# A change to a kernel

A Trainium2 kernel in Tile for eight cores. Each change is traced through the code before it is run; then its result is given, and at the end why.

## The inputs

From the reference program:

~~~python
D_MODEL = 1024
BATCH = 1
SEQ = 512
DEPTH = 1
DEC_BATCH = 1
DEC_SEQ = 2048
PAST_LEN = 128
MIX_WIDTH = D_MODEL
FOURIER_WIDTH = D_MODEL // 2
N_FOURIER_GROUPS = 4
FOURIER_GROUP = FOURIER_WIDTH // N_FOURIER_GROUPS
HEAD_DIM = 64
N_HEADS = (MIX_WIDTH - FOURIER_WIDTH) // HEAD_DIM
N_KV_HEADS = 2
Q_PER_KV = N_HEADS // N_KV_HEADS
ATTN_WIDTH = N_HEADS * HEAD_DIM
KV_WIDTH = N_KV_HEADS * HEAD_DIM
IN_WIDTH = FOURIER_WIDTH + ATTN_WIDTH + 2 * KV_WIDTH
WINDOW = 128
BLOCK = 128
D_FF = 4 * D_MODEL
LN_EPS = 1e-5
DEEPNORM_ALPHA = (2.0 * DEPTH) ** 0.25
DEEPNORM_BETA = (8.0 * DEPTH) ** -0.25
NEG_BIG = -1e30
kernel_name = 'hymba_fnet_swa_alibi_deepnorm_encoder'
_drawn_inputs = setup_float32
def setup_float32(seed: int = 0) -> dict:
    key = jax.random.key(0)
    ks = jax.random.split(key, 16)
    f32 = jnp.float32
    nrm = lambda k, shape, s: jax.random.normal(k, shape, f32) * s
    return {
        'x_prompt': nrm(ks[0], (BATCH, SEQ, D_MODEL), 1.0),
        'x_sample': nrm(ks[1], (DEC_BATCH, DEC_SEQ, D_MODEL), 1.0),
        'ln_emb_g': 1.0 + nrm(ks[2], (D_MODEL,), 0.02),
        'ln_emb_b': nrm(ks[3], (D_MODEL,), 0.02),
        'w_in': nrm(ks[4], (DEPTH, D_MODEL, IN_WIDTH), D_MODEL ** -0.5),
        'w_fourier': nrm(ks[5], (DEPTH, N_FOURIER_GROUPS, FOURIER_GROUP, FOURIER_GROUP), FOURIER_GROUP ** -0.5),
        'sink_logits': nrm(ks[6], (DEPTH, N_HEADS), 0.5),
        'w_out': nrm(ks[7], (DEPTH, MIX_WIDTH, D_MODEL), DEEPNORM_BETA * MIX_WIDTH ** -0.5),
        'ln_mix_g': 1.0 + nrm(ks[8], (DEPTH, D_MODEL), 0.02),
        'ln_mix_b': nrm(ks[9], (DEPTH, D_MODEL), 0.02),
        'w_ff1': nrm(ks[10], (DEPTH, D_MODEL, D_FF), D_MODEL ** -0.5),
        'w_ff2': nrm(ks[11], (DEPTH, D_FF, D_MODEL), DEEPNORM_BETA * D_FF ** -0.5),
        'ln_ffn_g': 1.0 + nrm(ks[12], (DEPTH, D_MODEL), 0.02),
        'ln_ffn_b': nrm(ks[13], (DEPTH, D_MODEL), 0.02),
    }
def setup_float32(seed=0):
    import zlib
    import numpy as np
    out = dict(_drawn_inputs(seed))
    spreads = {}
    factors = {'ln_emb_b': 2.796,
     'sink_logits': 8.0,
     'ln_mix_g': 7.653,
     'ln_mix_b': 7.287,
     'ln_ffn_g': 8.284,
     'ln_ffn_b': 7.924}
    for name, (base, spread) in spreads.items():
        noise = np.random.default_rng([zlib.crc32(name.encode()), seed]).standard_normal(out[name].shape)
        drawn = base * np.exp(spread * noise) if base else spread * noise
        out[name] = __import__('jax').numpy.asarray(drawn.astype(out[name].dtype))
    for name, factor in factors.items():
        out[name] = (out[name] * factor).astype(out[name].dtype)
    return out
def setup_inputs():
    return {k: jnp.asarray(v).astype(jnp.bfloat16) for k, v in setup_float32(0).items()}
~~~

## The kernel

This version passes the check below. Lines that stand in the diff are not repeated here, as marked.

~~~python
import ml_dtypes
import numpy as np
import concourse.bass as bass
import concourse.tile as tile
from concourse import mybir
from concourse.expressions import smax, smin
from concourse.libnrt import (
    PhysicalAddress,
    get_dma_mask_from_physical,
    logical_to_physical_core_id,
)
BF = mybir.dt.bfloat16
F32 = mybir.dt.float32
ALU = mybir.AluOpType
ACTF = mybir.ActivationFunctionType
AX = mybir.AxisListType
GROUPS = [list(range(8))]
ALPHA = 2.0 ** 0.25
EPS = 1e-5
MASK = -2.56e32
CORES = ("core_a", "core_b", "hbm")
def input_shard_spec():
    return {
        "x_sample": (None, CORES, None),
        "x_prompt": (None, CORES, None),
    }
def _tables():
    bf = ml_dtypes.bfloat16
    c = np.arange(128)
    ang = 2 * np.pi * np.outer(c, c) / 128
    C, S = np.cos(ang), np.sin(ang)
    chan = np.zeros((8, 128, 2, 2, 128))
    for r in range(8):
        a, b = r >> 2, (r >> 1) & 1
        phi = (-1.0) ** a * (1j ** b)
        chan[r, :, 0, 0], chan[r, :, 0, 1] = C, S
        chan[r, :, 1, 0] = phi.real * C - phi.imag * S
        chan[r, :, 1, 1] = phi.real * S + phi.imag * C
    seq = np.zeros((2, 128, 2, 2, 4, 512))
    seqp = np.zeros((2, 64, 2, 4, 256))
    for sh in range(2):
        for kk in range(2):
            s = 4 * np.arange(512) + 2 * kk + sh
            for j in range(4):
                th = 2 * np.pi * (np.outer(128 * j + np.arange(128), s) % 2048) / 2048
                seq[sh, :, kk, 0, j] = np.cos(th) / 512
                seq[sh, :, kk, 1, j] = -np.sin(th) / 512
        s = 2 * np.arange(256) + sh
        for j in range(4):
            th = 2 * np.pi * (np.outer(64 * j + np.arange(64), s) % 512) / 512 - (np.pi / 2) * (j >> 1) * sh
            seqp[sh, :, 0, j] = np.cos(th) / 256
            seqp[sh, :, 1, j] = -np.sin(th) / 256
    dist = np.zeros((8, 2, 64, 5, 320))
    for r in range(8):
        for s in range(5):
            if s < 4:
                q = 256 * r + 64 * s + np.arange(64)
                k = 256 * r + 64 * (s - 2) + np.arange(320)
                n = 2048
            else:
                q = 64 * r + np.arange(64)
                k = 64 * min(max(r - 2, 0), 3) + np.arange(320)
                n = 512
            rel = np.abs(k[None, :] - q[:, None])
            ok = (rel <= 128) & (k >= 0)[None, :] & (k < n)[None, :]
            dist[r, :, :, s] = np.where(ok, -rel, MASK)
    diag = np.zeros((128, 5, 128))
    diag[:, 0] = np.eye(128)
    isl = np.zeros((128, 4))
    for i in range(4):
        slope = np.repeat([2.0 ** -(i + 1), 2.0 ** -(i + 5)], 64)
        diag[:, 1 + i] = np.diag(slope)
        isl[:, i] = 1.0 / slope
# ... lines 74 to 80 stand in the diff
    chan_d, seq_d, seqp_d, dist_d, diag_d, isl_d, pair_d = [
        nc.inline_tensor(t, name=f"tab{i}") for i, t in enumerate(_tables())]
    pid_sp = nc.sync.partition_id()
    pid_v = nc.vector.partition_id()
    prev_v = nc.vector.snap(smax(pid_v, 1) - 1)
    next_v = nc.vector.snap(smin(pid_v + 1, 7))
    win_v = nc.vector.snap(smin(smax(pid_v, 2) - 2, 3))
    sh_sp = nc.sync.snap(pid_sp % 2)
    def load(out, in_):
        return nc.sync.dma_start(out=out, in_=in_)
    def bcast(v, n, p=128):
        return bass.AP(tensor=v.tensor, offset=v.offset, ap=[[0, p], [1, n]])
    xs, xp = ins["x_sample"][0], ins["x_prompt"][0]
    w_in, w_out, w_f = ins["w_in"][0], ins["w_out"][0], ins["w_fourier"][0]
    w_ff1, w_ff2 = ins["w_ff1"][0], ins["w_ff2"][0]
    def vec(name):
        v = ins[name]
# ... lines 98 to 104 stand in the diff
    def rtile(t):
        return small.tile([128, NC[t]], F32, name="r", tag="r" if t < 2 else "rp", bufs=2)
    def ps1(shape, dt, name):
        return psum.tile(shape, dt, name=name, tag="b1", bufs=8)
    x0 = [per.tile([128, NC[t]], BF, name=f"x0_{t}", tag=f"x0_{t}") for t in range(3)]
    x1 = [per.tile([128, NC[t]], BF, name=f"x1_{t}") for t in range(3)]
    def vec_tiles(nm, tag):
        return (per.tile([128, 2, 1024], BF, name=f"v{nm}", tag=f"v{tag}"),
                per.tile([128, 2, 512], BF, name=f"w{nm}", tag=f"w{tag}"))
    def load_vec(tiles, nm):
        for i, gb in enumerate("gb"):
            v = vec(f"ln_{nm}_{gb}")
            load(tiles[0][:, i, :], bcast(v, 1024))
            for c in range(2):
                load(tiles[1][64 * c:64 * c + 64, i, :], bcast(v[512 * c:512 * c + 512], 512, 64))
# ... lines 120 to 126 stand in the diff
    x1T = per.tile([128, 8, 320], BF, name="x1T")
    wo = per.tile([128, 8, 1024], BF, name="wo", tag="wo")
    ff1 = [per.tile([128, 8, 1024], BF, name="ff10", tag="ff10")]
    order = tc.manual_schedule(engines={mybir.EngineType.PE, mybir.EngineType.Activation, mybir.EngineType.DVE,
                                        mybir.EngineType.SP, mybir.EngineType.Pool})
    order.__enter__()
    early = tc.alloc_tile_pool(name="early", bufs=1)
    def et(shape, name, dt=BF, tag=None, bufs=None):
        kw = {} if bufs is None else {"bufs": bufs}
        return early.tile(shape, dt, name=name, tag=tag or name, **kw)
    xin = et([128, 2560], "xin")
    x0T = et([128, 8, 320], "x0T")
    win = et([128, 8, 1280], "win")
    chan = et([128, 2, 2, 128], "chan")
    wf = et([128, 4, 128], "wf")
    seq = et([128, 2, 2, 4, 512], "seq")
    seqp = et([64, 2, 4, 256], "seqp")
    dist = et([128, 5, 320], "dist")
    isl = et([128, 4], "isl")
    sinkb = et([128, 4], "sinkb")
    skc = et([128, 4], "skc")
    warm = et([128, 512], "warm", tag="ha")
# ... lines 149 to 159 stand in the diff
    nc.gpsimd.memset(qbd[:].bitcast(mybir.dt.uint32), 0)
    nc.gpsimd.memset(VP[64:128, 2, :], 0.0)
    dummy = small.tile([128, 1], F32, name="dummy")
    nc.scalar.activation(dummy[:], epst[:], ACTF.Sqrt)
    xv = [xin[:, 0:1024], xin[:, 1024:2048], xin[:, 2048:2560]]
    load(xv[0], xs[0:128, :])
    load(xv[1], xs[128:256, :])
    for c in range(2):
        load(xv[2][64 * c:64 * c + 64, :], xp[:, 512 * c:512 * c + 512])
# ... lines 169 to 175 stand in the diff
    load(chan[:].rearrange("p a b c -> p (a b c)"), chan_d[bass.ds(pid_sp, 1)].rearrange("o p f -> p (o f)"))
    load(wf[:], w_f.rearrange("g c d -> c g d"))
    load(win[:, :, 256:512], wv[:, :, 256:512])
# ... lines 179 to 187 stand in the diff
        for c in range(nch):
            nc.vector.bn_stats(st[:, c, :], src[:, 512 * c:512 * c + 512])
        return st
    def aggr(st):
# ... lines 192 to 213 stand in the diff
        for e in range(2):
            tp = ps1([128, nb, 128], BF, "tp")
            for b in range(nb):
                c0 = 128 * (nb * e + b)
                nc.tensor.transpose(tp[:, b, :], src[:, c0:c0 + 128], diag[:, 0, :])
            tps.append(tp)
        return tps
    def evac_scaled(tps, t, dst, base, engines="da"):
        for e in range(2):
            for k in range(4):
                if t < 2:
                    kk, i = 4 * e + k, tps[e][:, k, :]
                else:
                    kk, i = 2 * e + k % 2 + 4 * (k // 2), tps[e][:, k % 2, 64 * (k // 2):64 * (k // 2) + 64]
                g, bb = gbT[:, base + kk:base + kk + 1], gbT[:, base + 8 + kk:base + 9 + kk]
                o = dst[:, kk, COL[t]:COL[t] + NT[t]]
                if engines[e] == "d":
                    nc.vector.tensor_scalar(o, i, g, bb, ALU.mult, ALU.add)
                else:
                    nc.scalar.activation(o, i, ACTF.Identity, bias=bb, scale=g)
    def affine_pool(x, t, vt):
        v = vt[0] if t < 2 else vt[1]
        nc.gpsimd.tensor_tensor(x[:], x[:], v[:, 0, :], ALU.mult)
        nc.gpsimd.tensor_tensor(x[:], x[:], v[:, 1, :], ALU.add)
    junk = small.tile([128, 1024], BF, name="junk", tag="y")
    s1 = small.tile([128, 2], F32, name="s1")
    nc.scalar.activation(junk[:], xv[1], ACTF.Identity, scale=1.0 / 1024, accum_out=s1[:, 0:1])
    mv0 = aggr(stats(xv[0], 1024))
    stp = stats(xv[2], 512)
    rs0 = std(mv0[:, 1:2])
    nc.scalar.activation(junk[:], xv[1], ACTF.Square, scale=1.0 / 32, accum_out=s1[:, 1:2])
    normalize(x0[0][:], xv[0], mv0[:, 0:1], rs0)
    mvp = aggr(stp)
    pg = ps1([128, 32], BF, "pg")
    nc.tensor.transpose(pg[:], gbr[:], diag[0:32, 0, 0:32])
    nc.scalar.copy(gbT[:], pg[:])
    nv1 = small.tile([128, 1], F32, name="nv1")
    nc.vector.scalar_tensor_tensor(nv1[:], s1[:, 0:1], s1[:, 0:1], s1[:, 1:2], ALU.mult, ALU.subtract)
# ... lines 252 to 262 stand in the diff
    kvm = et([128, 704], "kvm")
    for t in range(3):
        p = ps1([128, 128], F32, "pv")
        for k in range(8):
            if t < 2:
                nc.tensor.matmul(p[:], x0T[:, k, COL[t]:COL[t] + 128], win[:, k, 1152:1280],
# ... lines 269 to 277 stand in the diff
        for k in range(8):
# ... lines 279 to 296 stand in the diff
            p = ps1([128, 512], F32, "pm")
            nc.tensor.matmul(p[:], chan[:, sh, ab, :], wf[:].rearrange("p g d -> p (g d)"), start=True, stop=True)
            (nc.vector.tensor_copy if ab else nc.scalar.copy)(
                mb[:, sh, :, ab, :], p[:].rearrange("p (g d) -> p g d", g=4))
    uT = et([128, 4, 320], "uT")
# ... lines 302 to 308 stand in the diff
        for sh in range(2):
            for gp in range(2):
                p = ps1([128, 2, 256], F32, "pab")
                for g in range(2):
                    nc.tensor.matmul(p[0:n, g, :], uT[:, 2 * gp + g, COL[t]:COL[t] + n],
# ... lines 314 to 347 stand in the diff
            for a in range(2):
                c0 = 512 + 256 * a + 64 * i
                nc.tensor.matmul(p[64 * a:64 * a + 64], win[:, k, c0:c0 + 64], x0T[:, k, :],
                                 start=(k == 0), stop=(k == 7))
# ... lines 352 to 357 stand in the diff
    Pb = [et([128, 4, 448], f"Pb{i}", tag=f"P{i}") for i in range(2)]
    nc.gpsimd.memset(Pb[0][:, :, 384:448], 0.0)
# ... lines 360 to 367 stand in the diff
        sm, ngm = sms[s]
        p = ps1([128, 512], F32, "psc")
        kk = KWf[:, 64 * s:64 * s + 320] if s < 4 else KPf
        sc = 321 if odd else 0
        nc.tensor.matmul(p[:, 1:321], diag[:, 1 + i, :], dist[:, s, :], start=True, stop=False,
# ... lines 373 to 379 stand in the diff
        nc.scalar.activation(Pb[odd][:, i, d0:d0 + 321], p[:, rng], ACTF.Exp, bias=ngm[:, i:i + 1],
                             accum_out=sm[:, i:i + 1])
    def T(s, h):
        odd = s % 2
        tp = ps1([128, 2, 3, 128], BF, "ptp")
        for u in range(2):
            for b in range(3):
                c0 = 128 * b + (0 if odd else 64)
                nc.tensor.transpose(tp[:, u, b, :], Pb[odd][:, 2 * h + u, c0:c0 + 128], diag[:, 0, :])
        PT[s, h] = et([128, 2, 3, 128], "PT", bufs=3)
        (nc.scalar.copy if h == 0 else nc.vector.tensor_copy)(PT[s, h][:], tp[:])
    obs = {}
    def PV(s, h):
        if h == 0:
            po[s] = ps1([128, 4, 128], F32, "po")
        for u in range(2):
            for b in range(3):
                vv = VW[:, s // 2 + b, :] if s < 4 else VP[:, b, :]
                nc.tensor.matmul(po[s][:, 2 * h + u, :], PT[s, h][:, u, b, :], vv,
                                 start=(b == 0), stop=(b == 2), skip_group_check=True)
        if h == 1:
            sm = sms[s][0]
            nc.vector.reciprocal(sm[:], sm[:])
            ob = obs[s] = et([128, 4, 64], "ob", bufs=2)
            for a in range(2):
                rr = slice(64 * a, 64 * a + 64)
                nc.vector.tensor_tensor(ob[rr], po[s][rr, :, rr], sm[rr].unsqueeze(2).to_broadcast([64, 4, 64]),
                                        ALU.mult)
    def O(s):
        ob = obs[s]
        tp = ps1([128, 2, 128], BF, "obt")
# ... lines 411 to 430 stand in the diff
            for j in range(4):
                for ab in range(2):
                    nc.tensor.matmul(p[:], Y[:, kk, j, 128 * ab:128 * ab + 128], seq[:, kk, ab, j, :],
                                     start=(j == 0 and ab == 0), stop=(j == 3 and ab == 1))
            nc.scalar.copy(os_[:, :, :, :, kk], p[:].rearrange("p (s j m) -> p s j m", s=8, j=2))
        else:
            p = ps1([128, 256], F32, "pfp")
            for j in range(4):
                for ab in range(2):
                    nc.tensor.matmul(p[:], YP[:, j, 128 * ab:128 * ab + 128], seqp[:, ab, j, :],
                                     start=(j == 0 and ab == 0), stop=(j == 3 and ab == 1))
            nc.vector.tensor_copy(op_[:], p[:].rearrange("p (s m) -> p s m", s=8))
    wov = w_out.rearrange("(k p) f -> p k f", p=128)
    f1v = w_ff1.rearrange("(k p) f -> p k f", p=128)
    def load_ff1(c):
        for q in range(4):
            load(ff1[c][:, :, 256 * q:256 * q + 256], f1v[:, :, 1024 * c + 256 * q:1024 * c + 256 * q + 256])
    def a2a2():
# ... lines 449 to 457 stand in the diff
            load(wo[:, 2 * q:2 * q + 2, :], wov[:, 2 * q:2 * q + 2, :])
# ... lines 459 to 473 stand in the diff
        st = small.tile([128, nch, 6], F32, name="st", tag=f"st{nch}")
        for half in range(nch):
            p = ps1([128, 512], F32, "pwo")
            for k in [4, 5, 6, 7, 0, 1, 2, 3]:
                lhsT = (ha[:, k - 4] if k >= 4 else hn[:, k])[:, COL[t]:COL[t] + NT[t]]
                for c in ([half] if t < 2 else [0, 1]):
                    o = p[:] if t < 2 else p[64 * c:64 * c + 64, :]
# ... lines 481 to 491 stand in the diff
                S(n)
        if j == 0:
            F2(0)
            F2(1)
# ... lines 496 to 518 stand in the diff
    ff1 += [late.tile([128, 8, 1024], BF, name=f"ff1{c}", tag=f"ff1{c}") for c in range(1, 4)]
    for c in range(1, 4):
        load_ff1(c)
    ff2 = late.tile([128, 32, 1024], BF, name="ff2")
# ... lines 523 to 528 stand in the diff
    def ffn1(f, lo, hi):
        p = ps1([128, hi - lo], F32, "pff")
        for k in range(8):
            nc.tensor.matmul(p[:], ff1[f // 8][:, k, 128 * (f % 8):128 * (f % 8) + 128], x1T[:, k, lo:hi],
                             start=(k == 0), stop=(k == 7))
# ... lines 534 to 561 stand in the diff
        for arm in tc.SwitchCoreId([mybir.EngineType.Pool], n=512):
            rank = arm.logical % 8
            base = arm.logical - rank
            me = arm.pa.phys
            phys = [logical_to_physical_core_id(base + k, arm.node_id_4 & 1, trn_type="TRN2") for k in range(8)]
            if rank:
                pa = PhysicalAddress.from_phys(phys[0])
                cc.remote_dma(recv[:, rank - 1], y, remote_sem=sem, pid=pa.pnc, routing_id=pa.rid,
                              dma_engine_mask=get_dma_mask_from_physical(me, phys[0]))
            else:
# ... lines 572 to 612 stand in the diff
            p = ps1([128, 512], F32, "pf2")
            cs = slice(512 * c, 512 * c + 512)
            for k in range(32):
# ... lines 616 to 651 stand in the diff
    small.release()
    per.release()
~~~

## The check

Each version is built for the chip and then run in the instruction-level simulator with its race detector on. The run must end, and the outputs must be finite and agree with the reference within bounds. A version can fail by a data race, a semaphore race, a deadlock, NaN or inf, wrong values, a read of memory that it has not written, or a refusal by the build. The simulator fills memory that was never written with NaN and refuses most reads of bytes that still belong to an earlier tile. Tile gives a tile its slot at its first write; tiles of one tag take their slots in the order in which the code first writes them, while other ready work may be reordered; a deadlock over slots is found when the kernel is built.

## Change 1, to the kernel above

~~~diff
--- before.py
+++ after.py
@@ -74,7 +74,8 @@
     tabs = [np.ascontiguousarray(t.astype(np.float32).astype(bf)) for t in
             (chan.reshape(8, 128, 512), seq.reshape(2, 128, 8192), seqp.reshape(2, 64, 2048),
              dist.reshape(8, 128, 1600), diag.reshape(128, 640), isl)]
-    pair = 0.5 * (np.arange(128)[:, None] % 64 == np.arange(128)[None, :] % 64)
+    i = np.arange(128)
+    pair = np.concatenate([-1.0 / (128 // m) * (i[:, None] % m == i[None, :] % m) for m in (64, 32)], axis=1)
     return tabs + [np.ascontiguousarray(pair.astype(np.float32))]
 def kernel(tc, ins, outs):
     nc = tc.nc
@@ -98,7 +99,8 @@
         return v[:] if len(v.shape) == 1 else v[0]
     NT = [128, 128, 64]
     NC = [1024, 1024, 512]
-    COL = [0, 128, 256]
+    COL = [0, 192, 128]
+    SLOT = [0, 1, 3, 4, 2]
     per = tc.alloc_tile_pool(name="per", bufs=1)
     small = tc.alloc_tile_pool(name="small", bufs=2)
     psum = tc.alloc_tile_pool(name="psum", bufs=1, space=bass.MemoryType.PSUM)
@@ -120,7 +122,7 @@
     vec_e = vec_tiles("e", "e")
     vec_m = vec_tiles("m", "m")
     diag = per.tile([128, 5, 128], BF, name="diag")
-    pair = per.tile([128, 128], F32, name="pair")
+    pair = per.tile([128, 2, 128], F32, name="pair")
     gbr = per.tile([32, 128], BF, name="gbr")
     gbT = per.tile([128, 32], F32, name="gbT")
     epst = per.tile([128, 1], F32, name="epst")
@@ -149,11 +151,11 @@
     qbd = et([128, 4, 5, 128], "qbd")
     VP = et([128, 3, 128], "VP")
     KV = et([128, 8, 704], "KV")
-    X = et([128, 8, 2, 256], "X")
+    X = et([128, 2, 8, 256], "X")
     XP = et([64, 8, 256], "XP")
     hf = et([128, 2, 8, 64], "hf")
     hfp = et([128, 8, 32], "hfp")
-    cc_ctx = tc.collective(replica_groups=GROUPS, shared_outs=[KV[:], X[:], XP[:], hf[:], hfp[:]], sems=3)
+    cc_ctx = tc.collective(replica_groups=GROUPS, shared_outs=[KV[:], X[:], XP[:], hf[:], hfp[:]], sems=5)
     cc = cc_ctx.__enter__()
     nc.vector.memset(warm[:], 0.0)
     nc.vector.memset(epst[:], EPS)
@@ -169,7 +171,7 @@
     load(diag[:].rearrange("p a b -> p (a b)"), diag_d[:, :])
     for i, nm in enumerate(["ln_emb_g", "ln_emb_b", "ln_mix_g", "ln_mix_b"]):
         load(gbr[8 * i:8 * i + 8, :], vec(nm).rearrange("(k p) -> k p", p=128))
-    load(pair[:], pair_d[:, :])
+    load(pair[:].rearrange("p a b -> p (a b)"), pair_d[:, :])
     wv = w_in.rearrange("(k p) f -> p k f", p=128)
     load(win[:, :, 1024:1280], wv[:, :, 1024:1280])
     load(win[:, :, 0:256], wv[:, :, 0:256])
@@ -179,9 +181,11 @@
     load(isl[:], isl_d[:, :])
     for a in range(2):
         load(sinkb[64 * a:64 * a + 64, :], bcast(ins["sink_logits"][0][4 * a:4 * a + 4], 4, 64))
-    for _ in range(10):
-        p = ps1([128, 512], F32, "pwarm")
-        nc.tensor.matmul(p[:], warm[:, 0:128], warm[:], start=True, stop=True)
+    def warm_up(n):
+        for _ in range(n):
+            p = ps1([128, 512], F32, "pwarm")
+            nc.tensor.matmul(p[:], warm[:, 0:128], warm[:], start=True, stop=True)
+    warm_up(12)
     def stats(src, ncol):
         nch = ncol // 512
         st = small.tile([128, nch, 6], F32, name="st", tag=f"st{nch}")
@@ -192,22 +196,24 @@
         mv = small.tile([128, 2], F32, name="mv")
         nc.vector.bn_aggr(mv[:], st[:].rearrange("p a b -> p (a b)"))
         return mv
-    def combine(mv):
+    def combine(mv, which=0, fill=None):
+        nc.vector.scalar_tensor_tensor(mv[:, 1:2], mv[:, 0:1], mv[:, 0:1], mv[:, 1:2], ALU.mult, ALU.add)
         pp = ps1([128, 2], F32, "pstat")
-        nc.tensor.matmul(pp[:], pair[:], mv[:], start=True, stop=True)
-        mu = small.tile([128, 2], F32, name="mu")
-        nc.vector.tensor_copy(mu[:], pp[:])
-        d = small.tile([128, 1], F32, name="dl")
-        nc.vector.tensor_tensor(d[:], mv[:, 0:1], mu[:, 0:1], ALU.subtract)
-        nc.vector.scalar_tensor_tensor(mv[:, 1:2], d[:], d[:], mu[:, 1:2], ALU.mult, ALU.add)
-        return mu[:, 0:1], mv[:, 1:2]
+        nc.tensor.matmul(pp[:], pair[:, which, :], mv[:], start=True, stop=True)
+        if fill is not None:
+            fill()
+        nm = small.tile([128, 2], F32, name="nm")
+        nc.vector.tensor_copy(nm[:], pp[:])
+        nv = small.tile([128, 1], F32, name="nv")
+        nc.vector.scalar_tensor_tensor(nv[:], nm[:, 0:1], nm[:, 0:1], nm[:, 1:2], ALU.mult, ALU.add)
+        return nm[:, 0:1], nv[:]
     def std(var, scale=1.0):
         rs = small.tile([128, 1], F32, name="rs", bufs=4)
         nc.scalar.activation(rs[:], var, ACTF.Sqrt, bias=epst[:], scale=scale)
         return rs
-    def normalize(out, src, mu, rs):
+    def normalize(out, src, mu, rs, neg=False):
         nc.vector.reciprocal(rs[:], rs[:])
-        nc.vector.tensor_scalar(out, src, mu, rs[:], ALU.subtract, ALU.mult)
+        nc.vector.tensor_scalar(out, src, mu, rs[:], ALU.add if neg else ALU.subtract, ALU.mult)
     def transposes(src, t):
         nb = NC[t] // 256
         tps = []
@@ -252,11 +258,13 @@
     rs1 = std(nv1[:], -1.0)
     tp0 = transposes(x0[0], 0)
     mup, varp = combine(mvp)
-    rsp = std(varp)
+    warm_up(3)
+    rsp = std(varp, -1.0)
     normalize(x0[1][:], xv[1], s1[:, 0:1], rs1)
     tp1 = transposes(x0[1], 1)
+    warm_up(3)
     evac_scaled(tp0, 0, x0T, 0)
-    normalize(x0[2][:], xv[2], mup, rsp)
+    normalize(x0[2][:], xv[2], mup, rsp, neg=True)
     tpp = transposes(x0[2], 2)
     evac_scaled(tp1, 1, x0T, 0)
     evac_scaled(tpp, 2, x0T, 0)
@@ -269,9 +277,9 @@
                                  start=(k == 0), stop=(k == 7))
             else:
                 for c in range(2):
-                    nc.tensor.matmul(p[64 * c:64 * c + 64], x0T[:, k, 256:320], win[:, k, 1152:1280],
+                    nc.tensor.matmul(p[64 * c:64 * c + 64], x0T[:, k, 128:192], win[:, k, 1152:1280],
                                      start=(k == 0), stop=(k == 7))
-        c0 = [256, 384, 576][t]
+        c0 = [320, 448, 576][t]
         nc.scalar.copy(kvm[:, c0:c0 + 128], p[:])
     def proj(c0):
         p = ps1([128, 320], F32, "pj")
@@ -279,18 +287,17 @@
             nc.tensor.matmul(p[:], win[:, k, c0:c0 + 128], x0T[:, k, :], start=(k == 0), stop=(k == 7))
         return p
     p = proj(1024)
-    nc.vector.tensor_copy(kvm[:, 0:256], p[:, 0:256])
-    nc.vector.tensor_copy(kvm[:, 512:576], p[:, 256:320])
+    nc.vector.tensor_copy(kvm[:, 0:320], p[:])
+    sv = seq[:].rearrange("p a b c d -> p (a b c d)")
+    def load_seq(q):
+        load(sv[:, q * 2048:(q + 1) * 2048],
+             seq_d[bass.ds(sh_sp, 1)].rearrange("o p f -> p (o f)")[:, q * 2048:(q + 1) * 2048])
+    load_seq(0)
     inc_kv = cc.remote_dma_broadcast_einops(KV[:], kvm[:], remote_sem=cc.sems[0], repeat="R p f -> S p R f")
-    sv = seq[:].rearrange("p a b c d -> p (a b c d)")
     nc.gpsimd.memset(win[0:1, 0:1, 512:514], 0.0)
     load(win[:, :, 512:768], wv[:, :, 512:768])
     load(win[:, :, 768:1024], wv[:, :, 768:1024])
     load(dist[:].rearrange("p a b -> p (a b)"), dist_d[bass.ds(pid_sp, 1)].rearrange("o p f -> p (o f)"))
-    def load_seq(q):
-        load(sv[:, q * 2048:(q + 1) * 2048],
-             seq_d[bass.ds(sh_sp, 1)].rearrange("o p f -> p (o f)")[:, q * 2048:(q + 1) * 2048])
-    load_seq(0)
     mb = et([128, 2, 4, 2, 128], "mb")
     for sh in range(2):
         for ab in range(2):
@@ -302,7 +309,7 @@
     for g in range(4):
         p = proj(128 * g)
         (nc.vector.tensor_copy if g % 2 else nc.scalar.copy)(uT[:, g, :], p[:])
-    zs = et([128, 8, 2, 256], "zs", tag="P0")
+    zs = et([128, 2, 8, 256], "zs", tag="P0")
     zp = et([64, 8, 256], "zp", tag="P1")
     for t in range(3):
         n = NT[t]
@@ -314,34 +321,49 @@
                                      mb[:, sh, 2 * gp + g].rearrange("p a d -> p (a d)"),
                                      start=(g == 0), stop=True, skip_group_check=True)
                 if t < 2:
-                    dst = zs[:].rearrange("p (g h) j f -> p g h j f", h=2)[:, 2 * gp:2 * gp + 2, sh, t, :]
+                    dst = zs[:, t].rearrange("p (g h) f -> p g h f", h=2)[:, 2 * gp:2 * gp + 2, sh, :]
                 else:
                     dst = zp[:].rearrange("p (g h) f -> p g h f", h=2)[:, 2 * gp:2 * gp + 2, sh, :]
                 (nc.vector.tensor_copy if gp == 0 else nc.scalar.copy)(dst, p[0:n])
     cc.wait_inc(cc.sems[0], inc_kv, acquire=[KV[:]])
-    inc_x = cc.remote_dma_broadcast_einops(
-        X[:].rearrange("p r j f -> p r (j f)"), zs[:].rearrange("p r j f -> p r (j f)"),
-        remote_sem=cc.sems[1], rearrange="R p S f -> S p R f")
-    inc_x += cc.remote_dma_broadcast_einops(XP[:], zp[:], remote_sem=cc.sems[1], rearrange="R p S f -> S p R f")
+    inc_x = []
+    for j in range(2):
+        inc_x.append(cc.remote_dma_broadcast_einops(X[:, j], zs[:, j], remote_sem=cc.sems[1 + j],
+                                                    rearrange="R p S f -> S p R f"))
+    inc_xp = cc.remote_dma_broadcast_einops(XP[:], zp[:], remote_sem=cc.sems[3], rearrange="R p S f -> S p R f")
     nc.gpsimd.memset(sv[0:1, 2048:2050], 0.0)
     load_seq(1)
     load_seq(2)
     load_seq(3)
     load(seqp[:].rearrange("p a b c -> p (a b c)"), seqp_d[bass.ds(sh_sp, 1)].rearrange("o p f -> p (o f)"))
     load_vec(vec_e, "emb")
-    cc.wait_inc(cc.sems[1], inc_x, acquire=[X[:], XP[:]])
+    for j in range(2):
+        cc.wait_inc(cc.sems[1 + j], inc_x[j], acquire=[X[:, j]])
+    cc.wait_inc(cc.sems[3], inc_xp, acquire=[XP[:]])
     KW = et([128, 4, 128], "KW")
     VW = et([128, 4, 128], "VW")
     KP = et([128, 5, 64], "KP")
-    nc.vector.tensor_copy(KW[:, 1:3, :].rearrange("p a b -> p (a b)"), kvm[:, 0:256])
-    nc.vector.tensor_copy(KW[:, 0:1, :], KV[:, bass.ds(prev_v, 1), 128:256])
+    nc.vector.tensor_copy(KW[:, 0:1, :], KV[:, bass.ds(prev_v, 1), 192:320])
+    nc.vector.tensor_copy(KW[:, 1, :], kvm[:, 0:128])
+    nc.vector.tensor_copy(KW[:, 2, :], kvm[:, 192:320])
     nc.vector.tensor_copy(KW[:, 3:4, :], KV[:, bass.ds(next_v, 1), 0:128])
-    nc.vector.tensor_copy(VW[:, 1:3, :].rearrange("p a b -> p (a b)"), kvm[:, 256:512])
-    nc.vector.tensor_copy(VW[:, 0:1, :], KV[:, bass.ds(prev_v, 1), 384:512])
-    nc.vector.tensor_copy(VW[:, 3:4, :], KV[:, bass.ds(next_v, 1), 256:384])
-    nc.vector.tensor_copy(KP[:], KV[:, bass.ds(win_v, 5), 512:576])
+    nc.vector.tensor_copy(VW[:, 0:1, :], KV[:, bass.ds(prev_v, 1), 448:576])
+    nc.vector.tensor_copy(VW[:, 1:3, :].rearrange("p a b -> p (a b)"), kvm[:, 320:576])
+    nc.vector.tensor_copy(VW[:, 3:4, :], KV[:, bass.ds(next_v, 1), 320:448])
+    nc.vector.tensor_copy(KP[:], KV[:, bass.ds(win_v, 5), 128:192])
     nc.vector.tensor_copy(VP[0:64, :, :], KV[0:64, bass.ds(win_v, 5), 576:704][:, 0:5:2, :])
     nc.vector.tensor_copy(VP[64:128, 0:2, :], KV[64:128, bass.ds(win_v, 5), 576:704][:, 1:5:2, :])
+    Y = et([128, 2, 4, 256], "Y", tag="mb")
+    YP = et([64, 4, 256], "YP", tag="uT")
+    V = et([128, 8, 256], "V", tag="xin")
+    def fold(j):
+        if j == 2:
+            nc.vector.tensor_tensor(YP[:], XP[:, 0:4], XP[:, 4:8], ALU.add)
+            return
+        Vj = V[:, j::2]
+        nc.vector.tensor_tensor(Vj, X[:, j, 0:4], X[:, j, 4:8], ALU.add)
+        nc.vector.tensor_tensor(Y[:, 0, j::2], V[:, j:4:2], V[:, 4 + j::2], ALU.add)
+        nc.vector.tensor_tensor(Y[:, 1, j::2], V[:, j:4:2], V[:, 4 + j::2], ALU.subtract)
     for i in range(4):
         p = ps1([128, 320], F32, "pq")
         for k in range(8):
@@ -352,6 +374,8 @@
         pv = p[:].rearrange("p (s q) -> p s q", s=5)
         nc.scalar.activation(qbd[0:64, i, :, 0:64], pv[0:64], ACTF.Copy, scale=0.125)
         nc.vector.tensor_scalar(qbd[64:128, i, :, 64:128], pv[64:128], 0.125, None, ALU.mult)
+        if i:
+            fold(i - 1)
     nc.vector.tensor_tensor(skc[:], sinkb[:], isl[:], ALU.mult)
     KWf = KW[:].rearrange("p a b -> p (a b)")
     KPf = KP[:].rearrange("p a b -> p (a b)")
@@ -360,8 +384,9 @@
     nc.gpsimd.memset(Pb[1][:, :, 0:64], 0.0)
     ha = et([128, 4, 320], "ha")
     sms, PT, po, sps = {}, {}, {}, {}
+    SEQ = [4, 0, 1, 2, 3]
     def S(n):
-        s, i = n // 4, n % 4
+        s, i = SEQ[n // 4], n % 4
         odd = s % 2
         if i == 0:
             sms[s] = (small.tile([128, 4], F32, name="sm"), small.tile([128, 4], F32, name="ngm"))
@@ -373,7 +398,7 @@
                          skip_group_check=True)
         nc.tensor.matmul(p[:, sc:sc + 1], diag[:, 1 + i, :], skc[:, i:i + 1], start=False, stop=False,
                          skip_group_check=True)
-        nc.tensor.matmul(p[:, 1:321], qbd[:, i, s, :], kk, start=False, stop=True, skip_group_check=True)
+        nc.tensor.matmul(p[:, 1:321], qbd[:, i, SLOT[s], :], kk, start=False, stop=True, skip_group_check=True)
         rng = slice(odd, odd + 321)
         nc.vector.tensor_reduce(ngm[:, i:i + 1], p[:, rng], AX.X, ALU.max, negate=True)
         d0 = 64 if odd else 63
@@ -411,20 +436,11 @@
         for ip in range(2):
             nc.tensor.transpose(tp[:, ip, :], ob[:, 2 * ip:2 * ip + 2, :].rearrange("p a b -> p (a b)"),
                                 diag[:, 0, :])
-        nc.scalar.copy(ha[:, :, 64 * s:64 * s + 64].rearrange("p (a i) q -> p i a q", a=2),
+        nc.scalar.copy(ha[:, :, 64 * SLOT[s]:64 * SLOT[s] + 64].rearrange("p (a i) q -> p i a q", a=2),
                        tp[:].rearrange("p i (a q) -> p i a q", a=2))
-    Y = et([128, 2, 4, 256], "Y", tag="mb")
-    YP = et([64, 4, 256], "YP", tag="uT")
     os_ = et([128, 8, 2, 32, 2], "os")
     op_ = et([128, 8, 32], "op", tag="wf")
     hn = et([128, 4, 320], "hn")
-    def fold():
-        V = et([128, 8, 256], "V", tag="xin")
-        Xf = X[:].rearrange("p r j f -> p (r j) f")
-        nc.vector.tensor_tensor(V[:], Xf[:, 0:8, :], Xf[:, 8:16, :], ALU.add)
-        nc.vector.tensor_tensor(Y[:, 0], V[:, 0:4], V[:, 4:8], ALU.add)
-        nc.vector.tensor_tensor(Y[:, 1], V[:, 0:4], V[:, 4:8], ALU.subtract)
-        nc.vector.tensor_tensor(YP[:], XP[:, 0:4], XP[:, 4:8], ALU.add)
     def F2(kk):
         if kk < 2:
             p = ps1([128, 512], F32, "pf")
@@ -449,9 +465,9 @@
         osv = os_[:].rearrange("p s j m k -> p s j (m k)")
         inc = 0
         for j in range(2):
-            inc += cc.remote_dma_broadcast_einops(hf[:, j], osv[:, :, j], remote_sem=cc.sems[2],
+            inc += cc.remote_dma_broadcast_einops(hf[:, j], osv[:, :, j], remote_sem=cc.sems[4],
                                                   rearrange="R p S f -> S p R f")
-        inc += cc.remote_dma_broadcast_einops(hfp[:], op_[:], remote_sem=cc.sems[2],
+        inc += cc.remote_dma_broadcast_einops(hfp[:], op_[:], remote_sem=cc.sems[4],
                                               rearrange="R p S f -> S p R f")
         nc.gpsimd.memset(wo[0:1, 0:1, 0:2], 0.0)
         for q in [2, 3, 0, 1]:
@@ -459,15 +475,15 @@
         load_ff1(0)
         load_vec(vec_m, "mix")
         affine_pool(x0[0], 0, vec_e)
-        cc.wait_inc(cc.sems[2], inc, acquire=[hf[:], hfp[:]])
+        cc.wait_inc(cc.sems[4], inc, acquire=[hf[:], hfp[:]])
         for j in range(2):
-            nc.gpsimd.tensor_copy(hn[:, :, 128 * j:128 * j + 128].rearrange("p g (u h) -> p g u h", h=2),
+            nc.gpsimd.tensor_copy(hn[:, :, 192 * j:192 * j + 128].rearrange("p g (u h) -> p g u h", h=2),
                                   hf[:, j].rearrange("p (g h) u -> p g u h", h=2))
-        nc.gpsimd.tensor_copy(hn[:, :, 256:320].rearrange("p g (u h) -> p g u h", h=2),
+        nc.gpsimd.tensor_copy(hn[:, :, 128:192].rearrange("p g (u h) -> p g u h", h=2),
                               hfp[:].rearrange("p (g h) u -> p g u h", h=2))
         affine_pool(x0[1], 1, vec_e)
         affine_pool(x0[2], 2, vec_e)
-    def w_out_ln(t):
+    def w_out_ln(t, hooks=None):
         r = rtile(t)
         ps = []
         nch = NC[t] // 512
@@ -481,11 +497,12 @@
                     nc.tensor.matmul(o, lhsT, wo[:, k, 512 * c:512 * c + 512], start=(k == 4), stop=(k == 3),
                                      skip_group_check=True)
             cs = slice(512 * half, 512 * half + 512)
+            if hooks:
+                hooks[half]()
             nc.vector.scalar_tensor_tensor(r[:, cs], x0[t][:, cs], ALPHA, p[:], ALU.mult, ALU.add)
             nc.vector.bn_stats(st[:, half, :], r[:, cs])
         return r, aggr(st)
-    units = [(s, h) for s in range(5) for h in range(2)]
-    fold()
+    units = [(s, h) for s in SEQ for h in range(2)]
     for j in range(-1, 11):
         for n in (2 * j + 2, 2 * j + 3):
             if n < 20:
@@ -496,23 +513,26 @@
             F2(2)
             a2a2()
         if j >= 3 and j % 2 == 1:
-            O((j - 3) // 2)
+            O(SEQ[(j - 3) // 2])
         if 0 <= j < 10:
             T(*units[j])
         if j == 9:
-            r0, mv0 = w_out_ln(0)
+            rp, mvp = w_out_ln(2)
         if j >= 1:
             PV(*units[j - 1])
     nc.scalar.activation(dummy[:], epst[:], ACTF.Sqrt)
+    mup, varp = combine(mvp)
+    rsp = std(varp, -1.0)
+    r0, mv0 = w_out_ln(0)
+    normalize(x1[2][:], rp[:], mup, rsp, neg=True)
     rs0 = std(mv0[:, 1:2])
     normalize(x1[0][:], r0[:], mv0[:, 0:1], rs0)
-    O(4)
-    r1, mv1 = w_out_ln(1)
-    tp0 = transposes(x1[0], 0)
-    evac_scaled(tp0, 0, x1T, 16, "aa")
+    O(3)
+    tpp = transposes(x1[2], 2)
+    r1, mv1 = w_out_ln(1, [lambda: evac_scaled(tpp, 2, x1T, 16, "aa"),
+                           lambda: evac_scaled(transposes(x1[0], 0), 0, x1T, 16)])
     rs1 = std(mv1[:, 1:2])
     normalize(x1[1][:], r1[:], mv1[:, 0:1], rs1)
-    rp, mvp = w_out_ln(2)
     cc_ctx.__exit__(None, None, None)
     early.release()
     late = tc.alloc_tile_pool(name="late", bufs=1, reuse_waits="tile")
@@ -523,6 +543,10 @@
     hT = per.tile([128, 32, 320], BF, name="hT", tag="wo")
     vec_f = vec_tiles("f", "e")
     load_vec(vec_f, "ffn")
+    vec_q = per.tile([128, 2, 256], BF, name="vec_q", tag="wm_q")
+    for i, gb in enumerate("gb"):
+        for c in range(4):
+            load(vec_q[32 * c:32 * c + 32, i, :], bcast(vec(f"ln_ffn_{gb}")[256 * c:256 * c + 256], 256, 32))
     f2v = w_ff2.rearrange("(k p) f -> p k f", p=128)
     for q in range(16):
         load(ff2[:, 2 * q:2 * q + 2, :], f2v[:, 2 * q:2 * q + 2, :])
@@ -534,28 +558,26 @@
         rl = small.tile([128, 320], BF, name="rl", bufs=3)
         nc.scalar.activation(rl[:, lo:hi], p[:], ACTF.Relu)
         nc.vector.tensor_tensor(hT[:, f, lo:hi], rl[:, lo:hi], rl[:, lo:hi], ALU.mult)
-    for f in range(3):
-        ffn1(f, 0, 128)
+    for f in range(6):
+        ffn1(f, 0, 192)
     tp1 = transposes(x1[1], 1)
-    mup, varp = combine(mvp)
-    rsp = std(varp)
     evac_scaled(tp1, 1, x1T, 16)
-    normalize(x1[2][:], rp[:], mup, rsp)
-    for f in range(3, 6):
-        ffn1(f, 0, 128)
-    tpp = transposes(x1[2], 2)
-    evac_scaled(tpp, 2, x1T, 16)
     for f in range(6, 8):
-        ffn1(f, 0, 128)
+        ffn1(f, 0, 192)
     for t in range(3):
         affine_pool(x1[t], t, vec_m)
     xrt = per.tile([128, 2, 512], BF, name="xrt", tag="x0_0")
-    xr = [xrt[:, 0, :], xrt[:, 1, :], x1[2]]
+    xqt = per.tile([128, 2, 256], BF, name="xqt", tag="x0_2")
+    xr = [xrt[:, 0, :], xrt[:, 1, :], xqt[:, 0, :], xqt[:, 1, :]]
     for i in range(2):
         for c in range(2):
             load(xr[i][64 * c:64 * c + 64, :], x1[1][64 * i:64 * i + 64, 512 * c:512 * c + 512])
+    for i in range(2):
+        for c in range(4):
+            p0 = 64 * (c // 2) + 32 * i
+            load(xr[2 + i][32 * c:32 * c + 32, :], x1[2][p0:p0 + 32, 256 * (c % 2):256 * (c % 2) + 256])
     for f in range(8):
-        ffn1(f, 128, 320)
+        ffn1(f, 192, 320)
     for f in range(8, 32):
         ffn1(f, 0, 320)
     def gather(cc, sem, y, recv):
@@ -572,41 +594,56 @@
                 cc.wait_entry_barrier(synchronizes=[recv[:]])
                 tot = sum(bin(get_dma_mask_from_physical(phys[k], me)).count("1") for k in range(1, 8))
                 cc.wait_inc(sem, tot, acquire=[recv[:]])
+    CW = [1024, 512, 512, 256, 256]
+    CT = [128, 64, 64, 32, 32]
+    C0 = [0, 192, 256, 128, 160]
     recvs = []
-    for t in range(4):
-        recv = (per if t == 0 else late).tile([128, 7, 512 if t else 1024], BF, name=f"recv{t}", tag=f"ff1{t}")
+    for n in range(5):
+        recv = (per if n == 0 else late).tile([128, 7, CW[n]], BF, name=f"recv{n}", tag=f"ff1{n}")
         nc.gpsimd.memset(recv[:].bitcast(mybir.dt.uint32), 0)
         recvs.append(recv)
-    def ffn2_part(n, p, ks, cs=slice(0, 512)):
-        w = cs.stop - cs.start
+    def ffn2_part(n, p, ks):
+        m, w = CT[n], CW[n]
         for k in ks:
-            for c in range(2):
-                rhs = ff2[:, k, 512 * c + cs.start:512 * c + cs.stop]
-                nc.tensor.matmul(p[64 * c:64 * c + 64, cs], hT[:, k, 64 + 64 * n:128 + 64 * n], rhs,
+            for c in range(128 // m):
+                nc.tensor.matmul(p[m * c:m * c + m, :], hT[:, k, C0[n]:C0[n] + m], ff2[:, k, w * c:w * c + w],
                                  start=(k == 0), stop=(k == 31), skip_group_check=True)
-    def finish(n, r, mu, rs):
-        nco = 512 if n else 1024
-        y = small.tile([128, nco], BF, name="y", tag="yp" if n else "y")
-        vv = vec_f[1] if n else vec_f[0]
-        normalize(y[:], r[:], mu, rs)
-        nc.vector.tensor_tensor(y[:], y[:], vv[:, 0, :], ALU.mult)
-        nc.vector.tensor_tensor(y[:], y[:], vv[:, 1, :], ALU.add)
+    def send(n, y):
         recv = recvs[n]
         gather(cc, cc.sems[n], y[:], recv)
         if n == 0:
             ov = outs[1][0].rearrange("(r j p) d -> j p r d", r=8, j=2)[0]
             load(ov[:, 0, :], y[:])
             load(ov[:, 1:8, :], recv[:])
+            return
+        m = CT[n]
+        if n < 3:
+            ov = outs[1][0].rearrange("(r j k) (c d) -> j c k r d", r=8, j=4, c=2)[n + 1]
         else:
-            if n < 3:
-                ov = outs[1][0].rearrange("(r j k) (c d) -> j c k r d", r=8, j=4, c=2)[n + 1]
-            else:
-                ov = outs[0][0].rearrange("(r k) (c d) -> c k r d", r=8, c=2)
-            for c in range(2):
-                load(ov[c][:, 0, :], y[64 * c:64 * c + 64])
-            for c in range(2):
-                load(ov[c][:, 1:8, :], recv[64 * c:64 * c + 64])
-    with tc.collective(replica_groups=GROUPS, shared_outs=[v[:] for v in recvs], sems=4) as cc:
+            ov = outs[0][0].rearrange("(r j k) (c d) -> j c k r d", r=8, j=2, c=4)[n - 3]
+        nc_ = 128 // m
+        for c in range(nc_):
+            load(ov[c][:, 0, :], y[m * c:m * c + m])
+        for c in range(nc_):
+            (nc.sync if c % 2 else nc.scalar).dma_start(out=ov[c][:, 1:8, :], in_=recv[m * c:m * c + m])
+    def finish0(r, mv):
+        y = small.tile([128, 1024], BF, name="y", tag="y")
+        normalize(y[:], r[:], mv[:, 0:1], std(mv[:, 1:2]))
+        nc.vector.tensor_tensor(y[:], y[:], vec_f[0][:, 0, :], ALU.mult)
+        nc.vector.tensor_tensor(y[:], y[:], vec_f[0][:, 1, :], ALU.add)
+        send(0, y)
+    def finish(n, r, mv):
+        w = CW[n]
+        vv = vec_f[1] if n < 3 else vec_q
+        g, b = vv[:, 0, :], vv[:, 1, :]
+        nmu, nvar = combine(mv, 0 if n < 3 else 1, lambda: nc.vector.tensor_tensor(r[:], r[:], g, ALU.mult))
+        rs = std(nvar, -1.0)
+        nc.vector.scalar_tensor_tensor(r[:], g, nmu, r[:], ALU.mult, ALU.add)
+        nc.vector.reciprocal(rs[:], rs[:])
+        y = small.tile([128, w], BF, name="y", tag=f"y{w}")
+        nc.vector.scalar_tensor_tensor(y[:], r[:], rs[:], b, ALU.mult, ALU.add)
+        send(n, y)
+    with tc.collective(replica_groups=GROUPS, shared_outs=[v[:] for v in recvs], sems=5) as cc:
         r = rtile(0)
         st = small.tile([128, 2, 6], F32, name="stf")
         for c in range(2):
@@ -616,36 +653,21 @@
                 nc.tensor.matmul(p[:], hT[:, k, 0:128], ff2[:, k, cs], start=(k == 0), stop=(k == 31))
             nc.vector.scalar_tensor_tensor(r[:, cs], x1[0][:, cs], ALPHA, p[:], ALU.mult, ALU.add)
             nc.vector.bn_stats(st[:, c, :], r[:, cs])
-        mv = aggr(st)
-        rs = std(mv[:, 1:2])
-        finish(0, r, mv[:, 0:1], rs)
+        finish0(r, aggr(st))
         prev = None
-        for n in range(1, 4):
-            p = ps1([128, 512], F32, "pf2h")
-            r = small.tile([128, 512], F32, name="rp", tag="rp", bufs=2)
-            if n < 3:
-                ffn2_part(n, p, range(8))
-            else:
-                ffn2_part(n, p, range(16), slice(0, 256))
+        for n in range(1, 5):
+            w = CW[n]
+            p = ps1([128, w], F32, "pf2h")
+            r = small.tile([128, w], F32, name="rp", tag=f"rp{w}" if w < 512 else "rp", bufs=2)
+            ffn2_part(n, p, range(12))
             if prev is not None:
-                mu, var = combine(prev[1])
-                finish(n - 1, prev[0], mu, std(var))
-            if n < 3:
-                ffn2_part(n, p, range(8, 32))
-                nc.vector.scalar_tensor_tensor(r[:], xr[n - 1][:], ALPHA, p[:], ALU.mult, ALU.add)
-                st = stats(r, 512)
-            else:
-                ffn2_part(n, p, range(16, 32), slice(0, 256))
-                st = small.tile([128, 2, 6], F32, name="stf")
-                for hh in range(2):
-                    cs = slice(256 * hh, 256 * hh + 256)
-                    if hh:
-                        ffn2_part(n, p, range(32), cs)
-                    nc.vector.scalar_tensor_tensor(r[:, cs], xr[n - 1][:, cs], ALPHA, p[:, cs], ALU.mult, ALU.add)
-                    nc.vector.bn_stats(st[:, hh, :], r[:, cs])
-            prev = (r, aggr(st))
-        mu, var = combine(prev[1])
-        finish(3, prev[0], mu, std(var))
+                finish(*prev)
+            ffn2_part(n, p, range(12, 32))
+            nc.vector.scalar_tensor_tensor(r[:], xr[n - 1], ALPHA, p[:], ALU.mult, ALU.add)
+            st = small.tile([128, 1, 6], F32, name="st", tag="st1")
+            nc.vector.bn_stats(st[:, 0, :], r[:])
+            prev = (n, r, aggr(st))
+        finish(*prev)
     order.__exit__(None, None, None)
     late.release()
     psum.release()
~~~

### Trace

1. Hunks, in order.
- Tables: `pair` becomes [128,256] with values -1/2 (mod 64) and -1/4 (mod 32).
- `COL` = [0,192,128], new `SLOT`: token columns are sample0 0:128, prompt 128:192, sample1 192:320.
- `pair` tile [128,2,128], with its load.
- `X`, `zs` become [128,2,8,256]; the first collective has 5 semaphores.
- `warm_up` 12+3+3 on PSUM tag `b1`.
- `combine` returns negated mean and negated variance; `normalize(neg)`.
- `kvm` layout, `load_seq(0)` moved ahead of the KV broadcast.
- Three exchanges on sems 1, 2, 3; hf on sem 4; new KW/VW/KP offsets.
- `Y`, `YP`, `V` (tags mb, uT, xin); `fold(j)` inside the q loop.
- `SEQ` order, `SLOT` in `S` and `O`, `hn` columns.
- `w_out_ln` hooks and order 2, 0, 1.
- `vec_q`, `ffn1` ranges, `xqt` (tag x0_2), five `recvs`, `ffn2_part`, `send`, `finish`, second collective with 5 semaphores.

2. `combine`. `mv[:,1]` becomes mean²+var = E[x²] per partition. The matmul gives `nm` = (-mu, -E2). `nv` = mu² - E2 = -var, and `std(.., -1.0)` takes sqrt(var+eps). `normalize(neg=True)` adds -mu. For `which=1`, partitions with equal p%32 are the four 256-column quarters of one token, weight 1/4. In `finish`: r·g, then g·(-mu)+r·g, then ·rs + b, which is the layer norm. The statistics were taken before `fill` overwrites `r`. The arithmetic agrees.

3. `kvm`. K copy: 0:128 sample0, 128:192 prompt, 192:320 sample1. V at 320, 448, 576, ending at 704. KW = prev[192:320], own[0:128], own[192:320], next[0:128]. VW = prev[448:576], own[320:576], next[320:448]. KP reads 128:192, VP 576:704. All 704 columns are written before the broadcast.

4. Exchanges. `zs[:, t]` "(g h)" index is 2g+sh, the destination rank, as before. `X[:, j]` is [p,R,f] and is written whole. Does each wait have one source? Sems 1, 2, 3 each take one broadcast and one `wait_inc` with that broadcast's count; sem 4 keeps the summed count of three. How `acquire=[X[:, j]]` treats a slice of a shared out is in lines not printed.

5. `fold`. Old: V[2r+j] = X[r,j] + X[r+4,j], r=0..3. New j=0: `V[:,0::2]` = rows 0,2,4,6; `V[:,0:4:2]` = 0,2; `V[:,4::2]` = 4,6; Y rows 0,2. j=1: rows 1,3 and 5,7; Y rows 1,3. Same sums. Trips i=1,2,3 give fold 0,1,2. The slots: xin was last read by `normalize(x0[2])`, mb and uT by the pab matmuls, all earlier in program order, so no slot cycle forms.

6. Attention. `qbd` slots follow x0T columns in 64s: slot 2 is the prompt, slots 3, 4 are sample blocks 2, 3; `SLOT` matches. With SEQ = 4,0,1,2,3, s=4 and s=0 both use `Pb[0]`. j=-1: S(4,i=0,1). j=0: S(4,i=2,3), T(4,0) reads rows 0,1. j=1: S(0,i=0,1) writes rows 0,1, already read; T(4,1) reads rows 2,3. j=2: S(0,i=2,3) follows that read. No row is overwritten early. `sm`, `ob` with 2 slots: PV(s,1) at j=2,4,..10, O at j=3,5,7,9 for s=4,0,1,2, then `O(3)`. `sm` of s=1 is first written at j=3, after PV(4,1) freed its slot at j=2.

7. `w_out_ln`. t=2 at j=9 reads `ha` 128:192 (O(4), j=3) and `hn` 128:192. t=0 reads 0:128 (O(0), O(1)). t=1 reads 192:320 after O(2) at j=9 and `O(3)`. Slot counts: `mv` (2): mvp, mv0, then mv1 after `combine(mvp)`. PSUM live at t=1: two tpp, one pwo, two tp0, within 8. Hook 0 uses tpp made before; hook 1 reads `x1[0]`, already normalized.

8. FFN1. f 0..7 covers 0:192 then 192:320; f 8..31 covers 0:320. Columns 0:192 of `x1T` are written by the hooks, 192:320 by tp1. All five `C0` ranges lie in written `hT`. `transposes(x1[t])` precede `affine_pool`.

9. `xr[2+i]`. `x1[2]` holds token p%64, column half p//64. i=1, c=3: p0 = 96, tokens 32..63, columns 768:1024, into partitions 96:128. The matmul n=4, c=3 uses `hT` 160:192 and `ff2` 768:1024. They agree, as do `vec_q` and the output view (token 64r+32j+k). `xqt` is 1024 B, the size of x0_2, whose last reader is `w_out_ln(2)`. n=1, 2 read 192:256, 256:320, output j=2, 3.

10. `ffn2_part` with m=32. Four groups share a bank, each on its own quadrant. The Trainium skill, PSUM page, states that groups in different quadrants of a bank are independent and that column tiles may write one bank together. The output at partitions 96:128 is new; the Trainium skill, TensorE page, lists 0/32/64/96 as tile positions and reports a 4×4 packing, while also noting an unsupported quadrant-3 bus entry. The listed positions make it legal. The `combine` matmul between k=11 and k=12 goes to another PSUM tile, so no bits are cleared.

11. `recvs`. n=0 in `per` tag ff10: 7×1024×2 = 14336 B in a 16384 B slot. n=1..3 reuse late tags ff11..ff13. n=4 has tag `ff14`, which no `ff1` tile uses (c = 1..3), so a new slot of 7×256×2 = 3584 B. It is memset before use. Other growth: `vec_q` 1024, `pair` 512, `rp256` 2048, `y256` 1024, `y512` replacing `yp`. About 8 KiB. The late phase holds ff2 64 KiB, ff11..13 48 KiB, tag wo 20 KiB, ff10 16 KiB, vectors 12 KiB, x0/x1/x1T 15 KiB, small roughly 21 KiB (r 8, rp 4, y 4, y512 2, rl 2): about 196 KiB, plus 8 gives about 204 against about 208.

12. In bytes. late: 65536+49152+3584 = 118272. per: x0 5120, x1 5120, vectors 12288, diag 1280, pair 1024, gbr 256, gbT 128, epst 32, x1T 5120, wo 20480, ff10 16384, vec_q 1024 = 68256. small: 8192+4096+4096+2048+1024+2048+1920, plus under 1500 of statistics = about 24900. Step 11's estimate was low: the sum is about 211400 against about 212800. It fits with about 1.5 KiB left. In the early phase X and zs keep their size, growth is about 4.5 KiB in per and small; printed early tiles sum near 108 KiB, so about 199 KiB.

13. `send`. y256 with 2 slots for n=3, 4; each gather has its own semaphore of five. The scalar-queue DMA reads `recv` after the acquire, a dependency Tile tracks. Each output element is named once.

14. Weighing. No fault is certain. The possible ones are build refusals: SBUF within about 1.5 KiB, and the matmul output at partition 96. The riskiest new access is `p[m*c:m*c+m, :]` with m=32, closed by `start=(k == 0)` on separate quadrants. The forecast is a pass.

Verdict before the run: it passes the check (chance of passing: 66 in 100).

### Result

The version was refused by the build.

~~~text
ValueError: Not enough space for pool "early" with 121.46875 kb per partition, max_allocated=0 in MemoryType.SB. There was 117.375 kb per partition left
Pool allocated at kernel.py:156
~~~

## Trying a fix

The message puts pool "early" at 121.46875 kb per partition and the space left for it at 117.375 kb, so 4.09375 kb are missing. "early" did not grow. What grew are `per` and `small`, which are allocated beside it: `pair` by 512 B, `vec_q` by 1024 B, the two `rp256` slots by 2048 B and the two `y256` slots by 1024 B, 4.5 kb in all. `y512` only replaces `yp`. The old margin was thus 0.40625 kb. Moving only the late-only items `vec_q`, `rp256` and `y256` out of these pools frees 4 kb, too little. The repair must supply at least 4.09375 kb. The narrow `r` fits the existing `rp` slots, and each late `y` fits a 2048 B slot of tag `y`. Sharing them saves 2048 + 3072 B, 5 kb.

~~~diff
--- before.py
+++ after.py
@@ -641,5 +641,5 @@
         nc.vector.scalar_tensor_tensor(r[:], g, nmu, r[:], ALU.mult, ALU.add)
         nc.vector.reciprocal(rs[:], rs[:])
-        y = small.tile([128, w], BF, name="y", tag=f"y{w}")
+        y = small.tile([128, w], BF, name="y", tag="y")
         nc.vector.scalar_tensor_tensor(y[:], r[:], rs[:], b, ALU.mult, ALU.add)
         send(n, y)
@@ -659,5 +659,5 @@
             w = CW[n]
             p = ps1([128, w], F32, "pf2h")
-            r = small.tile([128, w], F32, name="rp", tag=f"rp{w}" if w < 512 else "rp", bufs=2)
+            r = small.tile([128, w], F32, name="rp", tag="rp", bufs=2)
             ffn2_part(n, p, range(12))
             if prev is not None:
~~~

The space left becomes 122.375 kb against 121.46875 kb; "late" needs about 115.5 kb. The new risk is slot waits. `y` of n=2 waits for the send and store of n=0, n=3 for n=1, n=4 for n=2, and `r` of n=3 is written after `finish` of n=1. Each wait points backwards, so no cycle is expected. A fault that the refusal hid, such as the output at partition 96 or the sliced `acquire`, remains possible. Chance of passing: 77 in 100.

The patched version passed the check.

The run confirms that the shared tags make room for `early`, and that no slot deadlock or race follows; the patched version was not run on a chip. It cures the fault: by count 928 B stay spare. Neither hunk would do alone, by 2048 B or 3072 B against 4192 B. It gives up the separate slots of the narrow `r` and of the late `y` tiles, so `y` of n=2, the third of the tail, now waits for the send and store of n=0.

## Why change 1 failed

The code opens `per` and `small` before `early` and releases them last, so a tag first used in the FFN tail takes its space in the early phase too. Each tag costs its largest tile times `bufs`. Before the change only 416 B of spare space protected `early`, and nothing in the attention phase had to grow for that to be used up.

On a chip. The build refuses this version, so no program exists and nothing reaches a chip.

The trace in hindsight. Step 12 went wrong in its last sentence: "printed early tiles sum near 108 KiB, so about 199 KiB". The figure is about 13.5 KiB low. The sum over the `et(...)` tiles is 124384 B, with `win` 20480, `seq` 16384, `KV` 11264, `X` 8192, tag `P0` 8192 and `PT` 3×1536 among the terms. With the step's own 68256 for `per` and about 24900 for `small`, the early phase comes to about 217500 B against its limit of about 212800, a certain refusal.

The exact byte count was spent on the late phase, where 118272 B does fit in the space left. That `X` and `zs` "keep their size" is true but closes nothing, since the growth of about 4.5 KiB was set beside an early sum that was too low. Step 14's "SBUF within about 1.5 KiB" therefore described the wrong phase, and its "No fault is certain" was false. Its other suspicion, the matmul output at partition 96, stands unchanged in the patched version, which passed.

To carry over. When a change adds tags to pools that stay open for the whole kernel, add up in bytes every phase pool that must fit beside them, including one the change does not enlarge. The largest phase pool sets the margin, even if the new tags are used only in another phase.
